# A change to a kernel

A Trainium2 kernel in raw Bass. Each change is traced through the code before it is run; then its result is given, and at the end why.

## The inputs

From the reference program:

~~~python
D_MODEL = 2048
BATCH = 1
SEQ = 256
DEPTH = 1
HEAD_DIM = 128
A_HEADS = 12
DILATED_PATTERNS = ((128, 1), (512, 4), (2048, 16))
B_HEADS = 8
M_HEADS = 4
M_HEAD_DIM = 256
MEM_LEN = 256
A_WIDTH = A_HEADS * HEAD_DIM
B_WIDTH = B_HEADS * HEAD_DIM
M_WIDTH = M_HEADS * M_HEAD_DIM
N_BRANCH = 3
BLK = 128
REL_BUCKETS = 32
REL_MAX_DIST = 2048
EPS = 1e-6
IN_WIDTHS = (A_WIDTH, A_WIDTH, A_WIDTH, A_WIDTH,
             B_WIDTH, B_WIDTH, B_WIDTH, B_WIDTH, B_HEADS,
             M_WIDTH, M_WIDTH, N_BRANCH * D_MODEL)
IN_COLS = 4 * A_WIDTH + 4 * B_WIDTH + B_HEADS + 2 * M_WIDTH + N_BRANCH * D_MODEL
kernel_name = "hybrid_gated_dilated_fox_memory_block"
_drawn_inputs = setup_inputs
def setup_inputs(seed: int = 0) -> dict:
    key = jax.random.key(seed)
    ks = jax.random.split(key, 20)
    f32 = jnp.float32
    def gain(k, shape):
        return 1.0 + 0.02 * jax.random.normal(k, shape, f32)
    return {
        "x": jax.random.normal(ks[0], (BATCH, SEQ, D_MODEL), f32),
        "mem": jax.random.normal(ks[1], (BATCH, MEM_LEN, D_MODEL), f32),
        "norm_g": gain(ks[2], (DEPTH, D_MODEL)),
        "mem_norm_g": gain(ks[3], (DEPTH, D_MODEL)),
        "w_in": jax.random.normal(ks[4], (DEPTH, D_MODEL, IN_COLS), f32) * D_MODEL ** -0.5,
        "b_forget": jnp.linspace(2.0, 6.0, B_HEADS, dtype=f32)[None]
                    + 0.1 * jax.random.normal(ks[5], (DEPTH, B_HEADS), f32),
        "b_gate": 0.02 * jax.random.normal(ks[6], (DEPTH, N_BRANCH, D_MODEL), f32),
        "rel_bias": 0.1 * jax.random.normal(ks[7], (REL_BUCKETS, A_HEADS), f32),
        "q_norm_a": gain(ks[8], (DEPTH, HEAD_DIM)),
        "k_norm_a": gain(ks[9], (DEPTH, HEAD_DIM)),
        "q_norm_b": gain(ks[10], (DEPTH, HEAD_DIM)),
        "k_norm_b": gain(ks[11], (DEPTH, HEAD_DIM)),
        "q_norm_m": gain(ks[12], (DEPTH, M_HEAD_DIM)),
        "k_norm_m": gain(ks[13], (DEPTH, M_HEAD_DIM)),
        "w_mem_kv": jax.random.normal(ks[14], (DEPTH, D_MODEL, 2 * M_WIDTH), f32) * D_MODEL ** -0.5,
        "w_proj_a": jax.random.normal(ks[15], (DEPTH, A_WIDTH, D_MODEL), f32) * A_WIDTH ** -0.5,
        "w_proj_b": jax.random.normal(ks[16], (DEPTH, B_WIDTH, D_MODEL), f32) * B_WIDTH ** -0.5,
        "w_proj_m": jax.random.normal(ks[17], (DEPTH, M_WIDTH, D_MODEL), f32) * M_WIDTH ** -0.5,
        "w_out": jax.random.normal(ks[18], (DEPTH, D_MODEL, D_MODEL), f32) * D_MODEL ** -0.5,
    }
def setup_inputs(seed=0):
    import zlib
    import numpy as np
    out = dict(_drawn_inputs(seed))
    spreads = {}
    factors = {'norm_g': 8.0,
     'mem_norm_g': 8.0,
     'b_gate': 8.0,
     'rel_bias': 8.0,
     'q_norm_a': 8.0,
     'k_norm_a': 8.0,
     'q_norm_b': 8.0,
     'k_norm_b': 8.0,
     'q_norm_m': 8.0,
     'k_norm_m': 8.0}
    for name, (base, spread) in spreads.items():
        noise = np.random.default_rng([zlib.crc32(name.encode()), seed]).standard_normal(out[name].shape)
        drawn = base * np.exp(spread * noise) if base else spread * noise
        out[name] = __import__('jax').numpy.asarray(drawn.astype(out[name].dtype))
    for name, factor in factors.items():
        out[name] = (out[name] * factor).astype(out[name].dtype)
    return out
~~~

## The kernel

This version passes the check below. Parts that the changes do not touch are left out, as marked.

~~~python
import math
import numpy as np
import concourse.bass as bass
from concourse import mybir
from concourse.alu_op_type import AluOpType as ALU
F32 = mybir.dt.float32
F32R = mybir.dt.float32r
ACT = mybir.ActivationFunctionType
AX = mybir.AxisListType
P = 128
D = 2048
S = 256
TT = S // P
KT = D // P
CW = 512
A_HEADS, B_HEADS, M_HEADS, HD, MD = 12, 8, 4, 128, 256
# ... lines 17 to 23 left out
LK = 4
X_COLS = (0, 256, 512, 1024, 1536, 2048)
U_X = (None, None, 1, 3, 5)
U_SUMX = ((4, 0, 1024), (6, 1024, 512), (7, 1536, 512)), ((3, 0, 1024), (5, 1024, 512), (7, 1536, 512))
UK = 2
RING = 4
CU = KT // UK
BODY_U = 4 * CU
PROJ_K = (MW // P, AW // P, BW // P)
MERGE_U = 3 * CU + sum(PROJ_K) // UK
M_GROUPS = MW // CW
A_GROUPS = AW // CW
B_GROUPS = BW // CW
AB_GROUPS = A_GROUPS + B_GROUPS
GROUPS = M_GROUPS + AB_GROUPS
# ... lines 39 to 51 stand in the diff
U_TURN = (15, 23)
U_SCALE = 22
U_BIAS = 28
# ... lines 55 to 57 left out
U_PROBT = 9
U_PCOPY = 14
# ... lines 60 to 71 left out
def fixed(n, value):
    return isinstance(n, int) and n == value
def hybrid_block(nc, x, mem, norm_g, mem_norm_g, w_in, b_forget, b_gate, rel_bias,
# ... lines 75 to 78 left out
    hT = [sb("hT_hi", [P, KT, S], F32R), sb("hT_lo", [P, KT, S], F32R)]
    mT = [sb("mT_hi", [P, KT, S], F32R), sb("mT_lo", [P, KT, S], F32R)]
    ozT = [sb("ozT_hi", [P, sum(PROJ_K), S], F32R), sb("ozT_lo", [P, sum(PROJ_K), S], F32R)]
    raw = sb("w_raw", [P, RING, LK, CW])
    whi = sb("w_hi", [P, RING, UK, CW], F32R)
    wlo = sb("w_lo", [P, RING, UK, CW], F32R)
    group = sb("group", [P, 8 * 1024])
    def part(at, n):
        return group[:, at:at + n]
# ... lines 88 to 92 left out
    probs = part(5120, 4 * SEG).rearrange("p (h c) -> p h c", h=4)
    probs_m = part(5120, 1024).rearrange("p (h t c) -> p h t c", h=2, t=TT)
    bias = part(5120 + 4 * SEG, 4 * SEG).rearrange("p (h c) -> p h c", h=4)
    squares32 = part(5120 + 4 * SEG, 1024)
# ... lines 97 to 109 stand in the diff
    res = [r.rearrange("p (t c) -> p t c", t=TT) for r in res]
    cst = sb("cst", [P, P + S + S])
    ident = cst[:, 0:P]
    tri = cst[:, P:P + S]
    causal = cst[:, P + S:P + 2 * S]
    oh = sb("oh", [33, SEG])
    rel = sb("rel", [33, A_HEADS])
    dvec = oh[0:A_HEADS, :]
    gains = sb("gains", [P, 8])
# ... lines 119 to 127 stand in the diff
    half = sb("half", [P, 8])
    gx = sb("gx", [P, KT])
    gm = sb("gm", [P, KT])
# ... lines 131 to 133 left out
    rsx = sb("rsx", [P, 4])
# ... lines 135 to 144 left out
    crow_dram = nc.dram_tensor("forget_sums", (B_HEADS, S), F32, kind="Internal").ap()
    bias_dram = nc.dram_tensor("bias_tiles", (AB_GROUPS, P, 4, SEG), F32, kind="Internal").ap()
    turn_dram = [nc.dram_tensor(f"turned_{n}", (P, 4, 256), F32, kind="Internal").ap() for n in ("q", "k", "oz")]
    prob_dram = {k: nc.dram_tensor("turned_probs_" + k, (P, 4, n * 32), F32, kind="Internal").ap()
                 for k, n in prob_blocks.items()}
    acc = [[nc.alloc_psum_tensor(f"acc{c}{t}", [P, CW], F32) for t in range(TT)] for c in range(2)]
    side = [nc.alloc_psum_tensor(f"side{i}", [P, CW], F32) for i in range(4)]
    x_banks = side + acc[1] + side[0:2]
# ... lines 153 to 159 stand in the diff
    hi_done, lo_done, unit_used = sem("hi_done"), sem("lo_done"), sem("unit_used")
# ... lines 161 to 167 stand in the diff
    m_turned, m_out, m_in = sem("m_turned"), sem("m_out"), sem("m_in")
    squares, sums, means, roots = sem("squares"), sem("sums"), sem("means"), sem("roots")
    turned, turn_out = sem("turned"), sem("turn_out")
    prob_turned, prob_out, prob_in = sem("prob_turned"), sem("prob_out"), sem("prob_in")
    qT_in, kT_in, q_scaled = sem("qT_in"), sem("kT_in"), sem("q_scaled")
    z_tanh, gains_set = sem("z_tanh"), sem("gains_set")
    bias_in, bias_out, forget_out = sem("bias_in"), sem("bias_out"), sem("forget_out")
    gb_in, gate_tanh = sem("gb_in"), sem("gate_tanh")
# ... lines 176 to 184 stand in the diff
    x_c = x.rearrange("b (t p) d -> (b p) t d", p=P)
    w_in_v = w_in.rearrange("l (k p) n -> (l p) k n", p=P)
# ... lines 187 to 191 left out
    def body_chunks(kind, b):
        if kind == "m":
            return [(w_in_v[:, :, M0:], b * CW), (w_kv_v, b * CW), (w_kv_v[:, :, MW:], b * CW),
                    (w_in_v[:, :, M0 + MW:], b * CW)]
# ... lines 196 to 214 stand in the diff
                    for k in range(0, tiles, LK):
                        slot = i % RING
                        if i >= RING:
# ... lines 218 to 237 stand in the diff
                        if before is None and i == 4:
                            mem_half(1)
                            sp.dma_start(cst[:, P:], consts[:, P:]).then_inc(cst_in, 16)
                        if beside is not None:
                            beside(i)
                        i += 1
            def spread(dram, tile, signal):
                for i in range(4):
                    rows = slice(32 * i, 32 * i + 32)
                    sp.dma_start(dram[:, i].rearrange("(j p) n -> p j n", j=4),
                                 tile[rows].rearrange("p (j n) -> p j n", j=4)).then_inc(signal, 16)
            def gather(tile, dram, signal):
                sp.dma_start(tile, dram.rearrange("p i n -> p (i n)")).then_inc(signal, 16)
            def turn_write(norm, w):
                sp.wait_ge(turned, norm + 1)
# ... lines 253 to 261 left out
            def prob_turn(kind, a, i):
                if i == L_PROBT:
                    sp.wait_ge(prob_turned, a + 1)
                    spread(prob_dram[kind], prob_squares[kind], prob_out)
                if i == L_PROBT + 1:
                    sp.wait_ge(prob_out, 64 * a + 64)
                    gather(prob_squares[kind], prob_dram[kind], prob_in)
# ... lines 269 to 306 left out
            def merge(n, first, u0, before):
                c = (n - first) * CW
                views = [(w_in_v[:, :, G0 + i * D:], KT) for i in (2, 0, 1)]
# ... lines 310 to 315 stand in the diff
                loads([(w[:, :, first * CW:], c, tiles) for w, tiles in views], u0, before, beside)
            m0 = GROUPS * BODY_U
            merge(0, 0, m0, 2 * CU)
            with sp.Fori(1, NCH) as n:
# ... lines 320 to 322 left out
        def _(pool):
            pool.memset(half[:], -0.5).then_inc(pre["half"], 1)
            pool.wait_ge(pre["half"], 1)
            pool.memset(rel[32:33, :], 1.0).then_inc(pre["rel"], 1)
            pool.wait_ge(pre["rel"], 1)
            pool.wait_ge(pre["meanx"], 1)
            pool.tensor_tensor(rsx[:, 0:2], msx[:, 0:2], half[:, 0:2], ALU.pow).then_inc(pre["rootx"], 1)
            for i in range(2 * M_GROUPS):
                pool.wait_ge(means, i + 1)
                pool.tensor_tensor(rs[:, 0:4], ms[:, 0:4], half[:, 0:4], ALU.pow).then_inc(roots, 1)
                if i == 0:
                    pool.wait_ge(pre["meanm"], 1)
                    pool.wait_ge(pre["rootx"], 1)
                    pool.tensor_tensor(rsx[:, 2:4], msx[:, 2:4], half[:, 0:2], ALU.pow).then_inc(pre["rootm"], 1)
            with pool.Fori(2 * M_GROUPS, 2 * GROUPS) as i:
                pool.wait_ge(means, i + 1)
                pool.tensor_tensor(rs[:], ms[:], half[:], ALU.pow).then_inc(roots, 1)
        @block.scalar
        def _(act):
# ... lines 342 to 349 stand in the diff
                    act.wait_ge(unit_used, u0 + s - RING + 1)
                elif not fixed(u0, 0):
# ... lines 352 to 359 stand in the diff
                for i, (g, w) in enumerate(((q_norm_a, 1), (k_norm_a, 1), (q_norm_b, 1), (k_norm_b, 1),
                                            (q_norm_m, 2), (k_norm_m, 2))):
                    col = i if w == 1 else 4 + 2 * (i - 4)
                    act.dma_start(gains[:, col:col + w], g.rearrange("l (h p) -> p (l h)", p=P))\
                       .then_inc(small_in, 16)
            act.dma_start(rel[0:32, :], rel_bias).then_inc(small_in, 16)
            act.dma_start(oh[:], onehot).then_inc(small_in, 16)
            act.dma_start(bf[:], b_forget.to_broadcast([P, B_HEADS])).then_inc(small_in, 16)
            def tokens_hi(j):
                act.wait_ge(pre["gx"], 1)
# ... lines 370 to 377 stand in the diff
                act.dma_start(bias_dram[g, :, :, d0:d0 + n].rearrange("p h c -> h p c"), src).then_inc(bias_out, 16)
            def beside_first(s):
                for i, (u, c0, n) in enumerate(U_SUMX[0]):
                    if s == u:
# ... lines 382 to 389 stand in the diff
                if s == 1:
                    with nc.allow_non_contiguous_dma(reason="eight columns, once"):
                        act.dma_start(wf[:], w_in_v[:, :, F0:F0 + B_HEADS]).then_inc(wf_in, 16)
                for r in range(2):
                    for j in range(4):
                        if s == 8 + 3 * r + j // 2:
                            act.wait_ge(pre["mTp"], 4 * r + j + 1)
                            for i in range(2):
                                k = 8 * r + 2 * j + i
                                o = act.activation(mT[0][:, k], side[j][:, i * S:(i + 1) * S], ACT.Copy,
                                                   scale=gm[:, k:k + 1])
                            o.then_inc(pre["mT_hi"], 1)
                if s == 9:
                    act.wait_ge(wf_in, 16)
                    act.activation(wf_hi, wf[:], ACT.Copy).then_inc(pre["wf_hi"], 1)
# ... lines 405 to 422 left out
                if s in U_CROW:
                    i = U_CROW.index(s)
                    act.wait_ge(*((turn_out, 64 * 2) if i else (pre["crow_out"], 16)))
                    rows = crow_dram[4 * i:4 * i + 4].rearrange("(o h) c -> o h c", o=1)
# ... lines 427 to 450 left out
            def scale_q(kind, g):
# ... lines 452 to 460 left out
                if kind == "m":
                    for i in range(2):
                        o = act.activation(blocks[:, i::2], landed[:, i::2], ACT.Copy,
                                           scale=gq[:, AB_GROUPS + i:AB_GROUPS + i + 1])
# ... lines 465 to 486 left out
            def split_oz(k0, a, t):
                act.wait_ge(oz_in, 16 * a + 16)
                act.wait_ge(pre["fb"], 1)
                dst = ozT[0][:, bass.ds(k0, 4), t * P:(t + 1) * P].rearrange("p b (i s) -> p b i s", i=4)
                act.activation(dst, oz_landed[:, t], ACT.Copy).then_inc(oz_hi, 1)
            def attention(kind, a, k0, s):
                if s in U_PROBS:
                    exps(kind, a, U_PROBS.index(s))
                if s in U_SPLIT:
                    split_oz(k0, a, U_SPLIT.index(s))
            def body(kind, g, b, lc, attn):
                u0 = g * BODY_U
# ... lines 499 to 539 left out
            def merged_split(n, t):
                act.wait_ge(m_in, 16 * n + 16)
                act.wait_ge(unit_used, M_GROUPS * BODY_U)
                dst = mT[0][:, bass.ds(4 * n, 4), t * P:(t + 1) * P].rearrange("p b (i s) -> p b i s", i=4)
# ... lines 544 to 579 left out
            u0 = m0 + NCH * MERGE_U
            act.wait_ge(chunk_taken, 2 * (4 * GROUPS + 6 * NCH - 1))
            for n in range(NCH):
                act.dma_start(res[n], x_c[:, :, n * CW:(n + 1) * CW]).then_inc(res_in, 16)
            for s in range(NCH * CU):
# ... lines 585 to 587 left out
                if s >= CU and s % CU == 5:
                    n = s // CU - 1
                    act.wait_ge(chunk_taken, 2 * (4 * GROUPS + 6 * NCH + n + 1))
                    act.dma_start(out_v[:, :, n * CW:(n + 1) * CW], res[n]).then_inc(out_sem, 16)
            for t in range(TT):
                act.wait_ge(chunk_taken, 2 * (4 * GROUPS + 6 * NCH + NCH - 1) + t + 1)
                act.dma_start(out_v[:, t, (NCH - 1) * CW:], res[NCH - 1][:, t]).then_inc(out_sem, 16)
            act.wait_ge(out_sem, 16 * (NCH + 1))
# ... lines 596 to 601 stand in the diff
            def chain(name, n, ins):
                ins.then_inc(pre[name], 1)
                dve.wait_ge(pre[name], n)
            def token_squares(i, c0, n):
                dve.wait_ge(pre["xT"], (c0 + n) // 256)
                xr = x_sb[:, 1, c0:c0 + n]
                dve.tensor_tensor_reduce(out=xr, in0=xr, in1=xr, scale=1.0, scalar=0.0, op0=ALU.mult,
# ... lines 609 to 617 stand in the diff
            def norm_sums(g, norm, kind):
                heads, dim = (4, HD) if kind == "ab" else (2, MD)
                dve.wait_ge(squares, 2 * norm + 2)
# ... lines 621 to 651 left out
            def logits(kind, a, step):
                dve.wait_ge(scores_done, 2 * a + step + 1)
# ... lines 654 to 658 left out
                dve.wait_ge(pv_done, 2 * a)
                dve.wait_ge(oz_out, 64 * a)
                dve.memset(spare[:, step:step + 1], 0.0)
                for h in (2 * step, 2 * step + 1):
                    for i, c0, n in ((2 * h, 0, 2 * P), (2 * h + 1, 2 * P, P)):
                        o = dve.tensor_tensor_reduce(out=probs[:, h, c0:c0 + n], in0=side[h][:, c0:c0 + n],
                                                     in1=bias[:, h, c0:c0 + n], scale=1.0, scalar=3e38,
                                                     op0=ALU.add, op1=ALU.min, accum_out=rmin[:, i:i + 1])
                o.then_inc(logits_done, 1)
            def turn_probs(kind, a):
# ... lines 669 to 674 stand in the diff
                dve.wait_ge(prob_in, 16 * a + 16)
# ... lines 676 to 689 stand in the diff
                dve.reciprocal(inv[:, 0:n], den[:, 0:n]).then_inc(inv_done, 1)
                dve.wait_ge(inv_done, a + 1)
# ... lines 692 to 695 left out
            def gate_output(kind, a, step):
                dve.wait_ge(pv_done, 2 * a + step + 1)
                dve.wait_ge(rden_done, a + 1)
                dve.wait_ge(chunk_taken, 8 * a + 8)
                for j in range(2):
                    for t in range(TT):
                        if kind == "m":
                            if j:
                                continue
                            i, c0, n, ps = 2 * step + t, step * MD, MD, side[step][:, t * MD:(t + 1) * MD]
                        else:
                            h = 2 * step + j
                            i, c0, n = 2 * h + 1 - t, h * HD, HD
# ... lines 709 to 717 left out
                              silz.rearrange("p t (b j s) -> p (t b) j s", b=4, j=4)).then_inc(oz_turned, 1)
            def split_oz(k0, a, t):
# ... lines 720 to 735 stand in the diff
                if s == U_OZT:
                    turn_oz(a)
                if s in U_SPLIT:
                    split_oz(k0, a, U_SPLIT.index(s))
            def forget_bias(i):
# ... lines 741 to 745 left out
                o.then_inc(pre["fbias"], 1)
                dve.wait_ge(pre["fbias"], 2 * i + 1)
# ... lines 748 to 752 left out
            def beside_first(s):
# ... lines 754 to 756 left out
                if s == 8:
                    dve.wait_ge(pre["sumx0"], 3)
                    dve.wait_ge(pre["sumx1"], 3)
                    dve.reduce_sum(ssx[:, 0:2], sqx[:], AX.X).then_inc(pre["sumx"], 1)
                    dve.wait_ge(pre["sumx"], 1)
                    dve.tensor_scalar(msx[:, 0:2], ssx[:, 0:2], 1.0 / D, EPS, ALU.mult, ALU.add)\
                       .then_inc(pre["meanx"], 1)
                    dve.wait_ge(small_in, 16 * 9)
                    for i in range(AB_GROUPS):
                        c = 0 if i < A_GROUPS else 2
                        dve.scalar_tensor_tensor(gq[:, i:i + 1], gains[:, c:c + 1], -HD ** -0.5,
# ... lines 768 to 774 stand in the diff
                if s == 13:
                    dve.wait_ge(pre["rootx"], 1)
                    dve.tensor_scalar(hrx[:], rsx[:, 0:2], 0.5, None, ALU.mult).then_inc(pre["halfx"], 1)
                if s == 9:
                    dve.wait_ge(pre["wf_hi"], 1)
                    dve.tensor_tensor(wf_lo, wf[:], wf_hi.bitcast(F32), ALU.subtract).then_inc(pre["wf_lo"], 1)
                for r in range(2):
                    for j in range(4):
                        if s == 8 + 3 * r + j // 2:
                            dve.wait_ge(pre["mT_hi"], 4 * r + j + 1)
                            for i in range(2):
                                k = 8 * r + 2 * j + i
                                o = dve.scalar_tensor_tensor(mT[1][:, k], side[j][:, i * S:(i + 1) * S],
                                                             gm[:, k:k + 1], mT[0][:, k].bitcast(F32),
                                                             ALU.mult, ALU.subtract)
# ... lines 790 to 801 stand in the diff
                if s == 18:
                    dve.wait_ge(pre["e"], 1)
                    dve.tensor_scalar(ls[4][:], ls[3][:], 1.0, None, ALU.add).then_inc(pre["u"], 1)
                if s == 20:
                    dve.wait_ge(pre["ln"], 1)
                    chain("log1p", 1, dve.tensor_scalar(ls[1][:], ls[4][:], -1.0, None, ALU.add))
                    chain("log1p", 2, dve.tensor_tensor(ls[2][:], ls[3][:], ls[1][:], ALU.subtract))
                    chain("log1p", 3, dve.reciprocal(ls[6][:], ls[4][:]))
                    chain("log1p", 4, dve.tensor_tensor(ls[1][:], ls[2][:], ls[6][:], ALU.mult))
                    chain("log1p", 5, dve.tensor_tensor(ls[2][:], ls[1][:], ls[5][:], ALU.add))
                    chain("log1p", 6, dve.tensor_scalar(ls[6][:], ls[0][:], 0.0, None, ALU.min))
                    chain("log1p", 7, dve.tensor_tensor(ls[7][:], ls[6][:], ls[2][:], ALU.subtract))
                    dve.tensor_copy(ls[3][:], ls[7][:]).then_inc(pre["lf"], 1)
                if s == 23:
                    dve.wait_ge(pre["ccol"], 1)
                    dve.tensor_copy(ccol[:].rearrange("p t h -> p (t h)"), side[0][:, 0:TT * B_HEADS])\
                       .then_inc(pre["ccol_sb"], 1)
                    dve.tensor_copy(cT, side[1][0:B_HEADS, 0:S]).then_inc(pre["crow_sb"], 1)
# ... lines 820 to 825 left out
            def body(kind, g, attn, b=None):
                u0 = g * BODY_U
# ... lines 828 to 862 left out
            dve.tensor_copy(gm[:], acc[0][1][:, KT:2 * KT]).then_inc(pre["gx"], 1)
# ... lines 864 to 869 left out
            c0 = 4 * GROUPS
# ... lines 871 to 883 left out
            def merged_split(n, t):
                dve.wait_ge(m_hi, 2 * n + t + 1)
                hi, lo = (o[:, bass.ds(4 * n, 4), t * P:(t + 1) * P].rearrange("p b (i s) -> p b i s", i=4) for o in mT)
                dve.tensor_tensor(lo, oz_landed[:, t], hi.bitcast(F32), ALU.subtract).then_inc(m_lo, 1)
            def last_split(n, bank):
                dve.wait_ge(m_hi, 2 * n + bank + 1)
                tiles = slice(4 * n + 2 * bank, 4 * n + 2 * bank + 2)
                dve.tensor_tensor(mT[1][:, tiles], side[bank][:].rearrange("p (k s) -> p k s", k=2),
                                  mT[0][:, tiles].bitcast(F32), ALU.subtract).then_inc(m_lo, 1)
            def merge(n, attn):
                u0, c = m0 + n * MERGE_U, c0 + 6 * n
                for s in range(MERGE_U):
                    lo(u0, s)
                    if attn:
# ... lines 898 to 904 stand in the diff
                        if s == U_MERGEDT:
                            turn_merged(n - 1)
                        if s in U_MERGED_SPLIT:
                            merged_split(n - 1, U_MERGED_SPLIT.index(s))
                    for i in range(3):
                        for t in range(TT):
                            if s == 8 * i + 10 + t:
                                dve.wait_ge(unit_used, u0 + (i + 1) * CU)
                                dve.wait_ge(gb_in, 48 * n + 48)
                                if attn:
                                    dve.wait_ge(scores_done if i < 2 else pv_done, 2 * GROUPS)
# ... lines 916 to 939 left out
            u0 = m0 + NCH * MERGE_U
# ... lines 941 to 960 left out
        def _(pe):
            def passes(s, x_pair, k, j, t, banks, first, last):
                tok = slice(t * P, (t + 1) * P)
                hi, lo = x_pair[0][:, k + j, tok], x_pair[1][:, k + j, tok]
                pe.matmul(banks[t][:], hi, whi[:, s % RING, j], start=first and j == 0, stop=False)
# ... lines 966 to 973 stand in the diff
                        o = passes(s, x_pair, k, j, t, banks, first, last)
                o.then_inc(unit_used, 1)
            def chunk_free(c):
                pe.wait_ge(chunk_taken, 2 * c - 2)
            def transposes(banks, src, done):
                for blk in range(4):
                    for t in range(TT):
                        c0 = (blk % 2) * S + t * P
# ... lines 982 to 984 left out
            def scores(kind, a, step):
                pe.wait_ge(q_scaled, a + 1)
                pe.wait_ge(kT_in, 16 * a + 16)
                if fixed(a, 0):
                    pe.wait_ge(pre["crow_sb"], 1)
                else:
                    pe.wait_ge(oz_done, 2 * a)
                if kind == "m":
                    for t in range(TT):
                        for i in range(2):
                            o = pe.matmul(side[step][:, t * S:(t + 1) * S], qT[:, t, 2 * step + i],
                                          kT[:, :, 2 * step + i], start=i == 0, stop=i == 1)
                else:
                    for h in (2 * step, 2 * step + 1):
# ... lines 999 to 1016 stand in the diff
                bank = side[step]
                if kind == "m":
# ... lines 1019 to 1022 left out
                else:
                    for j in range(2):
                        h = 2 * step + j
                        cols = slice(h * HD, (h + 1) * HD)
                        pe.matmul(bank[:, j * S + P:(j + 1) * S], probs[:, h, 0:P], v_sb[:, 0, cols],
                                  start=True, stop=False)
                        pe.matmul(bank[:, j * S + P:(j + 1) * S], probs[:, h, P:2 * P], v_sb[:, 1, cols],
                                  start=False, stop=True)
# ... lines 1031 to 1042 stand in the diff
            def tokens_T(b):
                pe.wait_ge(x_in[b], 16)
                for j in range(X_COLS[b] // 256, X_COLS[b + 1] // 256):
                    if j >= 6:
                        pe.wait_ge(pre["x_lo"], 2 * (j - 5))
                    for i in range(2):
                        for t in range(TT):
                            k = 2 * j + i
                            c0 = i * S + t * P
                            o = pe.transpose(x_banks[j][:, c0:c0 + P], x_sb[:, t, k * P:(k + 1) * P], ident)
                    o.then_inc(pre["xT"], 1)
            def keep_clock(n):
                for _ in range(n):
                    pe.transpose(acc[0][0][:, 0:P], ident, ident)
            pe.wait_ge(ident_in, 16)
            keep_clock(4)
# ... lines 1059 to 1068 stand in the diff
                if s in (7, 10):
                    r = (7, 10).index(s)
                    pe.wait_ge(mem_in[r], 16)
                    pe.wait_ge(*((pre["mT_lo"], 4) if r else (pre["x_lo"], KT)))
                    for k in range(8 * r, 8 * r + 8):
                        bank = side[(k % 8) // 2]
                        for t in range(TT):
                            c0 = (k % 2) * S + t * P
                            o = pe.transpose(bank[:, c0:c0 + P], mem_sb[:, t, k * P:(k + 1) * P], ident)
                        if k % 2:
                            o.then_inc(pre["mTp"], 1)
                if s == 12:
# ... lines 1081 to 1090 stand in the diff
                    pe.wait_ge(pre["rel"], 1)
                    pe.matmul(side[2][0:A_HEADS, 0:SEG], rel[:], oh[:], start=True, stop=True)\
                      .then_inc(pre["dvec"], 1)
# ... lines 1094 to 1101 stand in the diff
                    pe.wait_ge(cst_in, 16)
                    pe.wait_ge(pre["lf"], 1)
                    pe.matmul(side[0][:, 0:B_HEADS], tri[:, 0:P], ls[7][:, 0], start=True, stop=True)
# ... lines 1105 to 1107 left out
                    pe.matmul(side[1][0:B_HEADS, P:S], ls[7][:, 1], tri[:, 0:P], start=False, stop=True)\
                      .then_inc(pre["ccol"], 1)
            def body(kind, g, attn):
                u0 = g * BODY_U
# ... lines 1112 to 1131 left out
            c0 = 4 * GROUPS
            def merge(n, attn):
                u0, c = m0 + n * MERGE_U, c0 + 6 * n
                s = 0
                chunks = [(hT, 0, KT)] * 3 + [(ozT, OZ_M, PROJ_K[0]), (ozT, OZ_A, PROJ_K[1]), (ozT, OZ_B, PROJ_K[2])]
                for w, (pair, k0, tiles) in enumerate(chunks):
# ... lines 1138 to 1144 stand in the diff
                        s += 1
            merge(0, ("ab", GROUPS - 1, OZ_A + 4 * (AB_GROUPS - 1)))
            with pe.Fori(1, NCH) as n:
                merge(n, None)
            u0, c = m0 + NCH * MERGE_U, c0 + 6 * NCH
# ... lines 1150 to 1201 left out
~~~

## The check

Each version is built for the chip and then run in the instruction-level simulator with its race detector on. The run must end, and the outputs must be finite and agree with the reference within bounds. A version can fail by a data race, a semaphore race, a deadlock, NaN or inf, wrong values, a read of memory that it has not written, or a refusal by the build. The simulator fills memory that was never written with NaN and refuses most reads of bytes that still belong to an earlier tile. The race detector takes semaphore waits and drains, with what follows from them, as order. Queue order serves between TensorE's matmuls and transposes, except in the row-tile case below; on another engine it does not order a compute instruction's write after an earlier compute instruction's read, whatever the distance. It also counts as data races, when nothing orders them, two engines on one PSUM bank and 32-partition quadrant, reads included; two matmuls from different row tiles of one tiling mode into one bank and quadrant; and two Pool instructions in which different Q7 cores both read or both write the same 16 partitions, the cores being counted from each operand's start partition. A wait on an engine's compute instruction covers its earlier compute instructions. Most reads of SBUF or PSUM bytes last written under another tensor's name are refused, padding included.

## Change 1, to the kernel above

~~~diff
--- before.py
+++ after.py
@@ -39,13 +39,11 @@
 NCH = D // CW
 OZ_M, OZ_A, OZ_B = 0, PROJ_K[0], PROJ_K[0] + PROJ_K[1]
 SEG = 3 * P
-S_SCORES = (0, 1)
-S_PROBT = (9, 10)
+S_SCORES = 1
 S_PV = 14
 U_Z = (2, 3)
 U_LOGITS = (3, 5)
 U_PROBS = (4, 6)
-U_COPY = (12, 13)
 U_OZ = (17, 18)
 U_SQ = (10, 18)
 U_NORM = (13, 21)
@@ -97,13 +95,16 @@
     prob_blocks = {"m": 4 * TT, "ab": 4 * 3}
     prob_flat = {k: part(5120, n * P) for k, n in prob_blocks.items()}
     prob_squares = {k: part(5120 + 4 * SEG, n * P) for k, n in prob_blocks.items()}
+    prob_blocks["last"], prob_flat["last"], prob_squares["last"] = 4 * 3, prob_flat["ab"], part(0, 4 * SEG)
     oz_squares = part(5120, 1024)
     oz_landed = part(3 * 1024, 1024).rearrange("p (i t b s) -> p t b i s", i=4, t=TT, b=4)
+    gx_rows, gm_rows = part(0, P)[0:KT], part(P, P)[0:KT]
+    x_sb = part(2 * D, 2 * D).rearrange("p (t d) -> p t d", t=TT)
     mem_sb = part(0, 2 * D).rearrange("p (t c) -> p t c", t=TT)
     waste = part(3 * D, D)
-    fbT = part(5120, S)[0:B_HEADS]
+    fbT = part(5120, S)[0:2 * B_HEADS]
     cT = part(5120, S)[0:B_HEADS]
-    gates = [part(1024 * i, 1024).rearrange("p (t c) -> p t c", t=TT) for i in range(3)]
+    gates = [part(at, 1024).rearrange("p (t c) -> p t c", t=TT) for at in (4096, 1024, 2048)]
     merged, product = silz, qn
     gate_b = part(5120 + 4 * SEG, 3 * CW).rearrange("p (i c) -> p i c", i=3)
     res = [part(0, 1024), part(1024, 1024), part(5120, 1024), part(5120 + 4 * SEG, 1024)]
@@ -119,9 +120,8 @@
     gq = sb("gq", [P, AB_GROUPS + 2])
     gcur = sb("gcur", [P, 1])
     wf = sb("wf", [P, KT, B_HEADS])
-    gx_rows, gm_rows = part(0, P)[0:KT], part(P, P)[0:KT]
-    x_sb = part(2 * D, 2 * D).rearrange("p (t d) -> p t d", t=TT)
-    wf_hi, wf_lo = (o[:, 0, 0:KT * B_HEADS].rearrange("p (k h) -> p k h", k=KT) for o in ozT)
+    wf_both = ozT[0][:, 0, 0:KT * 2 * B_HEADS].rearrange("p (k h) -> p k h", k=KT)
+    wf_hi, wf_lo = wf_both[:, :, 0:B_HEADS], wf_both[:, :, B_HEADS:]
     bf = sb("bf", [P, B_HEADS])
     ls = [sb(f"ls{i}", [P, TT, B_HEADS]) for i in range(8)]
     ccol = sb("ccol", [P, TT, B_HEADS])
@@ -153,7 +153,7 @@
     sem = nc.alloc_semaphore
     load_in = [sem(f"load_in{i}") for i in range(RING)]
     x_in = [sem(f"x_in{i}") for i in range(len(U_X))]
-    first_half_in = [sem(f"first_half_in{i}") for i in range(2)]
+    first_tile_in, first_half_in = [sem(f"first_tile_in{i}") for i in range(UK)], sem("first_half_in")
     g_in, mem_in = sem("g_in"), [sem(f"mem_in{i}") for i in range(2)]
     ident_in, cst_in = sem("ident_in"), sem("cst_in")
     small_in, wf_in = sem("small_in"), sem("wf_in")
@@ -161,7 +161,7 @@
     tail_done = sem("tail_done")
     chunk_taken = sem("chunk_taken")
     scores_done, logits_done, probs_done = sem("scores_done"), sem("logits_done"), sem("probs_done")
-    probT_done, probT_copied, pv_done = sem("probT_done"), sem("probT_copied"), sem("pv_done")
+    probT_copied, pv_done = sem("probT_copied"), sem("pv_done")
     inv_done, rden_done, oz_done = sem("inv_done"), sem("rden_done"), sem("oz_done")
     oz_turned, oz_out, oz_in = sem("oz_turned"), sem("oz_out"), sem("oz_in")
     oz_hi, oz_lo = sem("oz_hi"), sem("oz_lo")
@@ -176,9 +176,9 @@
     mixed, mergedT_done, m_hi, m_lo = sem("mixed"), sem("mergedT_done"), sem("m_hi"), sem("m_lo")
     res_in, out_sem = sem("res_in"), sem("out_sem")
     pre = {n: sem("pre_" + n) for n in (
-        "half rel gains gxT gx sumx0 sumx1 sumx meanx rootx halfx xT x_hi x_lo wf_hi wf_lo dvec dvec_sb dvec_out "
+        "half rel gains gxT gx sumx0 sumx1 sumx meanx rootx halfx xT x_hi x_lo wf_hi wf_lo dvec dvec_sb dvec_out w_hi w_lo "
         "summ meanm rootm mTp mT_hi mT_lo "
-        "fbT fbT_sb fb v0 v1 vneg e u ln log1p lf ccol ccol_sb crow_sb crow_out crow_in0 crow_in1 fbias").split()}
+        "fbT fbT_sb fb vb v0 v1 vneg e u ln log1p lf ccol ccol_sb crow_sb crow_out crow_in0 crow_in1 fbias").split()}
     x_v = x.rearrange("b (t p) d -> (b p) t d", p=P)
     mem_v = mem.rearrange("b (t p) d -> (b p) t d", p=P)
     out_v = out.rearrange("b (t p) d -> (b p) t d", p=P)
@@ -196,19 +196,21 @@
         if kind == "a":
             return [(w_in_v[:, :, i * AW:], b * CW) for i in range(4)]
         return [(w_in_v[:, :, B0 + i * BW - A_GROUPS * CW:], b * CW) for i in range(4)]
+    def x_cols(b):
+        return slice(X_COLS[b], X_COLS[b + 1])
     block = nc.Block()
     with block as block:
         @block.sync
         def _(sp):
             sp.dma_start(ident, consts[:, 0:P]).then_inc(ident_in, 16)
+            sp.dma_start(gx_rows, norm_g.rearrange("l (k p) -> (l k) p", p=P)).then_inc(g_in, 16)
             def load(view, col, k, slot):
                 sp.dma_start(raw[:, slot], view[:, k:k + LK, bass.ds(col, CW)]).then_inc(load_in[slot], 16)
             def mem_half(i):
                 cols = slice(i * D // 2, (i + 1) * D // 2)
                 sp.dma_start(mem_sb[:, :, cols], mem_v[:, :, cols]).then_inc(mem_in[i], 16)
-            def x_block(b):
-                cols = slice(X_COLS[b], X_COLS[b + 1])
-                sp.dma_start(x_sb[:, :, cols], x_v[:, :, cols]).then_inc(x_in[b], 16)
+            def sp_x(b):
+                sp.dma_start(x_sb[:, :, x_cols(b)], x_v[:, :, x_cols(b)]).then_inc(x_in[b], 16)
             def loads(chunks, u0, before, beside=None):
                 i = 0
                 for view, col, tiles in chunks:
@@ -218,20 +220,22 @@
                             sp.wait_ge(lo_done, u0 + 2 * (i - RING) + 2)
                         elif before is not None:
                             sp.wait_ge(lo_done, u0 + 2 * (last_use(slot, before) - before) + 2)
-                        if before is None and i < 2:
-                            for b in range(2):
-                                tiles_b = slice(UK * b, UK * b + UK)
-                                sp.dma_start(raw[:, slot, tiles_b], view[:, k:k + LK][:, tiles_b, bass.ds(col, CW)])\
-                                  .then_inc((first_half_in[i], load_in[slot])[b], 16)
-                                if i == 0 and b == 0:
-                                    x_block(0)
-                                    x_block(1)
-                                elif b:
-                                    x_block(i + 2)
+                        if before is None and i == 0:
+                            for j in range(UK):
+                                sp.dma_start(raw[:, 0, j], view[:, j, bass.ds(col, CW)]).then_inc(first_tile_in[j], 16)
+                            sp_x(1)
+                            sp.dma_start(raw[:, 0, UK:], view[:, UK:LK, bass.ds(col, CW)]).then_inc(load_in[0], 16)
+                            sp_x(2)
+                        elif before is None and i == 1:
+                            sp.dma_start(raw[:, 1, 0:UK], view[:, k:k + UK, bass.ds(col, CW)])\
+                              .then_inc(first_half_in, 16)
+                            sp.dma_start(raw[:, 1, UK:], view[:, k + UK:k + LK, bass.ds(col, CW)])\
+                              .then_inc(load_in[1], 16)
+                            sp_x(3)
                         else:
                             load(view, col, k, slot)
                         if before is None and i == 2:
-                            x_block(4)
+                            sp_x(4)
                         if before is None and i == 3:
                             sp.wait_ge(pre["gx"], 1)
                             mem_half(0)
@@ -310,6 +314,7 @@
                 views += [(w_pm, PROJ_K[0]), (w_pa, PROJ_K[1]), (w_pb, PROJ_K[2])]
                 def beside(i):
                     if fixed(n, 0):
+                        prob_turn("last", GROUPS - 1, i)
                         oz_turn(GROUPS - 1, i)
                     else:
                         merged_turn(n - 1, i)
@@ -342,8 +347,14 @@
             def hi(u0, s, lc, before=BODY_U):
                 ld = s // 2
                 slot = ld % RING
-                if fixed(u0, 0) and s in (0, 2):
-                    act.wait_ge(first_half_in[s // 2], 16)
+                if fixed(u0, 0) and s == 0:
+                    for j in range(UK):
+                        act.wait_ge(first_tile_in[j], 16)
+                        act.activation(whi[:, 0, j], raw[:, 0, j], ACT.Copy)\
+                           .then_inc(hi_done if j else pre["w_hi"], 1)
+                    return
+                if fixed(u0, 0) and s == 2:
+                    act.wait_ge(first_half_in, 16)
                 else:
                     act.wait_ge(load_in[slot], 16 * lc[slot] + 16 * (ld // RING + 1))
                 if s >= RING:
@@ -352,8 +363,8 @@
                     act.wait_ge(unit_used, u0 + last_use(s, before) - before + 1)
                 act.activation(whi[:, s % RING], raw[:, slot, UK * (s % 2):UK * (s % 2) + UK], ACT.Copy)\
                    .then_inc(hi_done, 1)
-            for rows, g in ((gx_rows, norm_g), (gm_rows, mem_norm_g)):
-                act.dma_start(rows, g.rearrange("l (k p) -> (l k) p", p=P)).then_inc(g_in, 16)
+            act.dma_start(x_sb[:, :, x_cols(0)], x_v[:, :, x_cols(0)]).then_inc(x_in[0], 16)
+            act.dma_start(gm_rows, mem_norm_g.rearrange("l (k p) -> (l k) p", p=P)).then_inc(g_in, 16)
             act.wait_ge(pre["half"], 1)
             act.activation(spare[:, 0:1], half[:, 0:1], ACT.Tanh)
             with nc.allow_non_contiguous_dma(reason="vectors of a few hundred words, once"):
@@ -370,8 +381,8 @@
                 act.wait_ge(pre["xT"], j + 1)
                 for i in range(2):
                     k = 2 * j + i
-                    o = act.activation(hT[0][:, k], x_banks[j][:, i * S:(i + 1) * S], ACT.Copy, scale=gx[:, k:k + 1])
-                o.then_inc(pre["x_hi"], 1)
+                    act.activation(hT[0][:, k], x_banks[j][:, i * S:(i + 1) * S], ACT.Copy, scale=gx[:, k:k + 1])\
+                       .then_inc(pre["x_hi"], 1)
             def gather_bias(g, piece):
                 c0, n, d0 = ((0, 2 * P, 0), (P, P, 2 * P))[piece]
                 src = bass.AP(rel_dram.tensor, g * 4 * SEG + P - 1 + c0, [[SEG, 4], [-1, P], [1, n]])
@@ -382,8 +393,8 @@
                         act.wait_ge(pre["xT"], (c0 + n) // 256)
                         xr = x_sb[:, 0, c0:c0 + n]
                         act.activation(xr, xr, ACT.Square, accum_out=sqx[:, 0, i:i + 1]).then_inc(pre["sumx0"], 1)
-                if s in (12, 13):
-                    t = s - 12
+                if s in (13, 14):
+                    t = s - 13
                     act.wait_ge(*(pre["summ"], t) if t else (pre["sumx1"], 3))
                     act.activation(waste, mem_sb[:, t], ACT.Square, accum_out=ssx[:, 2 + t:3 + t])\
                        .then_inc(pre["summ"], 1)
@@ -596,6 +607,12 @@
         @block.vector
         def _(dve):
             def lo(u0, s):
+                if fixed(u0, 0) and s == 0:
+                    for j in range(UK):
+                        dve.wait_ge(*((hi_done, 1) if j else (pre["w_hi"], 1)))
+                        dve.tensor_tensor(wlo[:, 0, j], raw[:, 0, j], whi[:, 0, j].bitcast(F32), ALU.subtract)\
+                           .then_inc(lo_done if j else pre["w_lo"], 1)
+                    return
                 dve.wait_ge(hi_done, u0 + s + 1)
                 dve.tensor_tensor(wlo[:, s % RING], raw[:, (s // 2) % RING, UK * (s % 2):UK * (s % 2) + UK],
                                   whi[:, s % RING].bitcast(F32), ALU.subtract).then_inc(lo_done, 1)
@@ -609,9 +626,9 @@
                                          op1=ALU.add, accum_out=sqx[:, 1, i:i + 1]).then_inc(pre["sumx1"], 1)
             def tokens_lo(j):
                 dve.wait_ge(pre["gx"], 1)
-                dve.wait_ge(pre["x_hi"], j + 1)
                 for i in range(2):
                     k = 2 * j + i
+                    dve.wait_ge(pre["x_hi"], k + 1)
                     dve.scalar_tensor_tensor(hT[1][:, k], x_banks[j][:, i * S:(i + 1) * S], gx[:, k:k + 1],
                                              hT[0][:, k].bitcast(F32), ALU.mult, ALU.subtract)\
                        .then_inc(pre["x_lo"], 1)
@@ -669,6 +686,8 @@
                 dve.wait_ge(probs_done, 2 * a + 2)
                 if fixed(a, 0):
                     dve.wait_ge(forget_out, 16 * B_GROUPS)
+                elif fixed(a, GROUPS - 1):
+                    dve.wait_ge(scores_done, 2 * GROUPS)
                 dve.transpose(prob_squares[kind].rearrange("p (j n s) -> p n j s", j=4, s=32),
                               prob_flat[kind].rearrange("p (n j s) -> p n j s", j=4, s=32)).then_inc(prob_turned, 1)
             def order_probs(kind, a):
@@ -676,14 +695,6 @@
                 dve.tensor_copy(prob_flat[kind].rearrange("p (n i s) -> p n i s", i=4, s=32),
                                 prob_squares[kind].rearrange("p (i n s) -> p n i s", i=4, s=32))\
                    .then_inc(probT_copied, 2)
-            def copy_probT(kind, a, step):
-                dve.wait_ge(probT_done, step + 1)
-                if kind == "m":
-                    o = dve.tensor_copy(probs_m[:, step].rearrange("p t c -> p (t c)"), side[step][:])
-                else:
-                    for h in (2 * step, 2 * step + 1):
-                        o = dve.tensor_copy(probs[:, h], side[h][:, 0:SEG])
-                o.then_inc(probT_copied, 1)
             def half_inverse(kind, a):
                 n = 8 if kind == "ab" else 4
                 dve.wait_ge(probs_done, 2 * a + 2)
@@ -720,16 +731,13 @@
                 dve.wait_ge(oz_hi, 2 * a + t + 1)
                 hi, lo = (o[:, bass.ds(k0, 4), t * P:(t + 1) * P].rearrange("p b (i s) -> p b i s", i=4) for o in ozT)
                 dve.tensor_tensor(lo, oz_landed[:, t], hi.bitcast(F32), ALU.subtract).then_inc(oz_lo, 1)
-            def attention(kind, a, k0, s, last=False):
+            def attention(kind, a, k0, s):
                 if s in U_LOGITS:
                     logits(kind, a, U_LOGITS.index(s))
-                if s == U_PROBT and not last:
-                    turn_probs(kind, a)
-                if s == U_PCOPY and not last:
-                    order_probs(kind, a)
-                if s in U_COPY and last:
-                    copy_probT(kind, a, U_COPY.index(s))
-                if s == U_COPY[1] + 1:
+                if s == U_PROBT:
+                    turn_probs("last" if fixed(a, GROUPS - 1) else kind, a)
+                if s == U_PCOPY:
+                    order_probs("last" if fixed(a, GROUPS - 1) else kind, a)
                     half_inverse(kind, a)
                 if s in U_OZ:
                     gate_output(kind, a, U_OZ.index(s))
@@ -768,7 +776,7 @@
                                                  gains[:, c + 1:c + 2], ALU.mult, ALU.mult)
                     dve.scalar_tensor_tensor(gq[:, AB_GROUPS:], gains[:, 4:6], -MD ** -0.5, gains[:, 6:8],
                                              ALU.mult, ALU.mult).then_inc(pre["gains"], 1)
-                if s == 14:
+                if s == 15:
                     dve.wait_ge(pre["summ"], TT)
                     dve.tensor_scalar(msx[:, 2:4], ssx[:, 2:4], 1.0 / D, EPS, ALU.mult, ALU.add)\
                        .then_inc(pre["meanm"], 1)
@@ -790,12 +798,17 @@
                             o.then_inc(pre["mT_lo"], 1)
                 if s == 14:
                     dve.wait_ge(pre["fbT"], 1)
-                    dve.tensor_copy(fbT, side[0][0:B_HEADS, 0:S]).then_inc(pre["fbT_sb"], 1)
+                    dve.tensor_copy(fbT, side[0][0:2 * B_HEADS, 0:S]).then_inc(pre["fbT_sb"], 1)
                 if s == 16:
                     dve.wait_ge(pre["fb"], 1)
+                    both = side[1][:, 0:TT * 2 * B_HEADS].rearrange("p (t w h) -> p t w h", t=TT, w=2)
                     for t in range(TT):
-                        o = dve.scalar_tensor_tensor(ls[0][:, t], side[1][:, t * B_HEADS:(t + 1) * B_HEADS],
-                                                     rsx[:, t:t + 1], bf[:], ALU.mult, ALU.add)
+                        o = dve.scalar_tensor_tensor(ls[1][:, t], both[:, t, 1], rsx[:, t:t + 1], bf[:],
+                                                     ALU.mult, ALU.add)
+                    chain("vb", 1, o)
+                    for t in range(TT):
+                        o = dve.scalar_tensor_tensor(ls[0][:, t], both[:, t, 0], rsx[:, t:t + 1], ls[1][:, t],
+                                                     ALU.mult, ALU.add)
                     chain("v0", 1, o)
                     chain("v1", 1, dve.tensor_scalar(ls[1][:], ls[0][:], -1.0, None, ALU.mult))
                     dve.tensor_tensor(ls[2][:], ls[0][:], ls[1][:], ALU.min).then_inc(pre["vneg"], 1)
@@ -898,7 +911,7 @@
                         for t in range(TT):
                             if s == U_Z[t] + 1:
                                 silu(attn[1], t)
-                        attention(*attn, s, last=True)
+                        attention(*attn, s)
                     else:
                         if s in (2, 3):
                             mix_last(n - 1, s - 2, c - 1)
@@ -966,8 +979,13 @@
                 pe.matmul(banks[t][:], hi, wlo[:, s % RING, j], start=False, stop=False)
                 return pe.matmul(banks[t][:], lo, whi[:, s % RING, j], start=False, stop=last and j == UK - 1)
             def unit(u0, s, x_pair, k, banks, first, last):
-                pe.wait_ge(lo_done, u0 + s + 1)
+                if not fixed(u0 + s if isinstance(u0, int) else u0, 0):
+                    pe.wait_ge(lo_done, u0 + s + 1)
                 for j in range(UK):
+                    if isinstance(u0, int) and u0 + s == 0:
+                        if j:
+                            tokens_T(1)
+                        pe.wait_ge(*((lo_done, 1) if j else (pre["w_lo"], 1)))
                     if isinstance(u0, int) and u0 + s < CU:
                         pe.wait_ge(pre["x_lo"], k + j + 1)
                     for t in range(TT):
@@ -999,18 +1017,6 @@
                         pe.matmul(side[h][:, 0:S], qT[:, 1, h], kT[:, :, h], start=True, stop=True)
                         o = pe.matmul(side[h][:, S:SEG], qT[:, 0, h], kT[:, 0, h], start=True, stop=True)
                 o.then_inc(scores_done, 1)
-            def probT(kind, a, step):
-                pe.wait_ge(probs_done, 2 * a + step + 1)
-                if kind == "m":
-                    for t in range(TT):
-                        for k in range(TT):
-                            c0 = (2 * t + k) * P
-                            o = pe.transpose(side[step][:, c0:c0 + P], probs_m[:, step, t, k * P:(k + 1) * P], ident)
-                else:
-                    for h in (2 * step, 2 * step + 1):
-                        for c0 in range(0, SEG, P):
-                            o = pe.transpose(side[h][:, c0:c0 + P], probs[:, h, c0:c0 + P], ident)
-                o.then_inc(probT_done, 1)
             def pv(kind, a, step):
                 pe.wait_ge(probT_copied, 2 * a + step + 1)
                 pe.wait_ge(chunk_taken, 8 * a + 6)
@@ -1031,12 +1037,10 @@
                         o = pe.matmul(bank[:, j * S:j * S + P], probs[:, h, 2 * P:], v_sb[:, 0, cols],
                                       start=True, stop=True)
                 o.then_inc(pv_done, 1)
-            def attention(kind, a, k0, s, last=False):
-                for step in range(2):
-                    if s == S_SCORES[step]:
-                        scores(kind, a, step)
-                    if s == S_PROBT[step] and last:
-                        probT(kind, a, step)
+            def attention(kind, a, k0, s):
+                if s == S_SCORES:
+                    scores(kind, a, 0)
+                    scores(kind, a, 1)
                 if s == S_PV:
                     pv(kind, a, 0)
                     pv(kind, a, 1)
@@ -1059,10 +1063,9 @@
             pe.wait_ge(g_in, 32)
             pe.transpose(acc[0][1][:, 0:KT], gx_rows, ident[0:KT, 0:KT])
             pe.transpose(acc[0][1][:, KT:2 * KT], gm_rows, ident[0:KT, 0:KT]).then_inc(pre["gxT"], 1)
-            for b in range(2):
-                keep_clock((8, 4)[b])
-                tokens_T(b)
-            keep_clock(8)
+            keep_clock(4)
+            tokens_T(0)
+            keep_clock(10)
             def beside_first(s):
                 if s in U_X:
                     tokens_T(U_X.index(s))
@@ -1081,10 +1084,10 @@
                     pe.wait_ge(pre["mT_lo"], 8)
                     pe.wait_ge(pre["wf_lo"], 1)
                     for k in range(KT):
-                        dst = side[0][0:B_HEADS, 0:S]
-                        pe.matmul(dst, wf_hi[:, k], hT[0][:, k], start=k == 0, stop=False)
-                        pe.matmul(dst, wf_hi[:, k], hT[1][:, k], start=False, stop=False)
-                        o = pe.matmul(dst, wf_lo[:, k], hT[0][:, k], start=False, stop=k == KT - 1)
+                        pe.matmul(side[0][0:2 * B_HEADS, 0:S], wf_both[:, k], hT[0][:, k], start=k == 0, stop=False,
+                                  skip_group_check=True)
+                        o = pe.matmul(side[0][0:B_HEADS, 0:S], wf_hi[:, k], hT[1][:, k], start=False,
+                                      stop=k == KT - 1, skip_group_check=True)
                     o.then_inc(pre["fbT"], 1)
                 if s == 13:
                     pe.wait_ge(small_in, 16 * 9)
@@ -1094,8 +1097,8 @@
                 if s == 15:
                     pe.wait_ge(pre["fbT_sb"], 1)
                     for t in range(TT):
-                        o = pe.transpose(side[1][:, t * B_HEADS:(t + 1) * B_HEADS], fbT[:, t * P:(t + 1) * P],
-                                         ident[0:B_HEADS, 0:B_HEADS])
+                        o = pe.transpose(side[1][:, 2 * t * B_HEADS:2 * (t + 1) * B_HEADS],
+                                         fbT[:, t * P:(t + 1) * P], ident[0:2 * B_HEADS, 0:2 * B_HEADS])
                     o.then_inc(pre["fb"], 1)
                     pe.wait_ge(pre["dvec_sb"], 1)
                 if s == 22:
@@ -1138,7 +1141,7 @@
                     chunk_free(c + w)
                     for k in range(0, tiles, UK):
                         if attn:
-                            attention(*attn, s, last=True)
+                            attention(*attn, s)
                             if w >= 3 and k == 0:
                                 pe.wait_ge(oz_lo, 2 * (M_GROUPS, M_GROUPS + A_GROUPS, GROUPS)[w - 3])
                         unit(u0, s, pair, k0 + k, acc[w % 2], k == 0, k == tiles - UK)
~~~

### Trace

1. Hunks in order.
- Constants: `S_SCORES` becomes 1; `S_PROBT` and `U_COPY` go.
- Layout: a "last" kind with squares at `part(0, 1536)`. `gates[0]` moves from 0 to 4096. `fbT` becomes 16 partitions. `gx_rows`, `gm_rows` and `x_sb` are defined earlier with the same addresses.
- `wf_both`: both halves in `ozT[0]` tile 0.
- Semaphores: `first_tile_in` (2), one `first_half_in`, `w_hi`, `w_lo`, `vb`; `probT_done` goes.
- SP: `gx_rows` load, first two tiles sent on separate semaphores, x blocks reordered, `prob_turn("last")` in merge 0.
- ACT: `hi` of unit 0 per tile, x block 0 and `gm_rows` loads, `x_hi` per tile, memory squares at 13 and 14.
- DVE: `lo` of unit 0, `x_hi` waits, last-group turn, mean at 15, two-part forget bias.
- PE: `tokens_T(1)` inside unit 0, `probT` removed, scores together, forget matmuls with 16 rows.

2. First loads. At i=0 the SP sends `raw[:, 0, 0]` and `raw[:, 0, 1]` on separate semaphores, then tiles 2:4 on `load_in[0]`. ACT unit 0 waits for each tile's 16; unit 1 waits for `load_in[0]`, with 16 to meet. Load 1 gives `first_half_in` 16 for unit 2 and `load_in[1]` 16 for unit 3. Full counts with one load each, so no wait can be met by a different increment. `g_in` receives two DMAs from two queues, but the printed wait is 32, their total.

3. Does unit 0 hand over completely? ACT raises `w_hi` for tile 0 and `hi_done` for tile 1. DVE raises `w_lo`, then `lo_done` to 1. PE skips the general wait only for `u0 + s` equal to 0, then waits `w_lo` at j=0 and `lo_done` 1 at j=1. For a loop-register `u0`, `fixed(u0, 0)` is false and the old wait stays. Slot 0 is refilled after `lo_done` 2, and `whi` slot 0 is rewritten at s=4 after `unit_used` 1. The counts agree.

4. x tiles. Block 0 is columns 0:256, tiles 0 and 1, which unit 0 needs as `x_lo` 1 and 2. `tokens_T(1)` runs before j=1 and supplies tiles 2 and 3 for unit 1. Block 2 is turned at s=1, tiles 4 to 7, for unit 2. `x_hi` now counts tiles and `tokens_lo` waits k + 1, which fits. The side-bank reuse at j=6 waits `x_lo` 2, tiles 0 and 1, correct since `x_lo` already counted tiles. `gx`/`gm` are read from `acc[0][1]` before `gx` rises, and the first unit's `x_lo` wait follows `gx`.

5. Can startup deadlock? PE j=0 needs `w_lo` and `x_lo` 1, and only then issues the second `xT`. If ACT called `tokens_hi(1)` before `hi` of unit 0, or DVE called `tokens_lo(1)` before `lo`, a cycle would close. Those calls are in left-out lines. The printed definitions do not force such an order; this remains the open risk.

6. Forget projection. `wf_both` takes 16 x 16 = 256 words, exactly one ozT tile. The k=0 matmul with start writes 16 partitions by 256 columns. The second adds `wf_hi` times low tokens to partitions 0:8, where the first has set the bits. Partitions 8:16 hold `wf_lo` times high tokens. The three products match the old ones. PSUM bits are per quadrant and column, and only one start clears them, so no partial sum is lost. `skip_group_check` is set for both shapes.

7. Transposing gives 16 columns per t, 32 in all, and `both` reads w=0 high, w=1 low. `ls[1] = low*r + bf`, a wait on `vb`, `ls[0] = high*r + ls[1]`, a wait on `v0`, then `ls[1]` is rewritten. Each op has one PSUM input. ozT tile 0 is overwritten by ACT `split_oz` only after `fb`, and PE has read the weights by then.

8. Memory squares move to 13 and 14 while `waste` spans 6144 to 8192, over `squares32`. Can DVE work at s=15 overtake them? The wait on `summ` now sits at 15 too. A DVE `lo` for 15 waits `hi_done` 16, raised by ACT's `hi(15)`, later than its step-14 work; a wait on an engine's compute instruction covers its earlier compute instructions. With `lo` leading the step, as in the printed merge, that orders it. Pool raises `roots` for i=0 before waiting `meanm`, so DVE's step 13 cannot lock against step 15.

9. Last group, a = 6. DVE at 9 waits `probs_done` 14 and `scores_done` 14, then writes 0:1536. The query and key data read by scores are finished. SP waits `prob_turned` 7, spreads, waits `prob_out` 64*6+64 = 448, gathers; `prob_in` is 112 at DVE step 14. `order_probs` lifts `probT_copied` from 12 to 14; pv waits 13 and 14. `prob_blocks["last"]` is added before `prob_dram` is built, so the [128, 4, 384] DRAM tensor exists. Its own region leaves `gate_b` at 6656 untouched.

10. `gates[1]` at 1024:2048 overlaps those squares. Its DVE step 18 waits `unit_used` u0+16. PE unit 15 follows pv at 14, which waits `probT_copied`, so the squares have been read. The order holds without relying on the DVE queue.

11. `gates[0]` at 4096 is written at 10 after `scores_done`. What lives there? The lines are left out. It cannot be v if 2048 is v, as the `pv_done` wait for `gates[2]` suggests; silz there would be fatal, since step 17 still needs it. The q result written at step 13 of group 0, while `mem_sb` (0:4096) is still being read, fits 4096, making the alias `product`. Accesses by DVE five or more units apart are ordered through `lo_done`, `unit_used`, `hi_done`, which covers `mix_last` at 2 and 3 against 10, and the projection of 6 units.

12. Removed `probT` carried the PE wait on `probs_done`; DVE's `turn_probs` now waits for 2a+2 and pv follows it. Scores for step 0 at s=1 are only later, and logits begin at 3. `half_inverse` stays at 14.

13. Weighing: no printed line yields a fault. Riskiest is the alias of `gates[0]` at 4096 plus `tokens_T(1)` in unit 0, both touching unseen lines. The riskiest printed access, squares at 0:1536, is closed by `dve.wait_ge(scores_done, 2 * GROUPS)`. The forecast is a pass; a startup deadlock or a race at 4096 would be the alternatives.

Verdict before the run: it passes the check (chance of passing: 80 in 100).

### Result

The version failed with a data race.

~~~text
PsumBankConflict: PSUM bank conflict (core 0): DVE READ(side0) and the earlier Activation READ(side0) both use PSUM bank 4, partitions 0-31, and nothing orders them: the earlier instruction is Activation instruction #14 and engine DVE is only synchronized with Activation instructions through #13.
Prior Instruction I-901 : ACT Activation out=[dt.float32r@hT_hi_set+256:[[4096, 128], [1, 256]]] in=[dt.float32@side0_set+256:[[512, 128], [1, 256]], 0, dt.float32@gx_set+1:[[16, 128], [1, 1]], 0] func=ActivationFunctionType.Copy  update:S[pre_x_hi]++1
Current Instruction I-2236 : DVE TensorScalarPtr wait:S[pre_x_hi]>=1 out=[dt.float32r@hT_lo_set:[[4096, 128], [1, 256]]] in=[dt.float32@side0_set:[[512, 128], [1, 256]], dt.float32@gx_set:[[16, 128], [1, 1]], dt.float32@hT_hi_set:[[4096, 128], [1, 256]]] op0=AluOpType.mult reverse0=False op1=AluOpType.subtract reverse1=False apply_transpose=False is_tensor_scalar_addr=False is_scalar_tensor_tensor=True is_tensor_tensor_scan=False negate_second_output=False  update:S[pre_x_lo]++1
~~~

## Trying a fix

The message sets two reads of PSUM bank 4 against each other. Prior I-901 is ACT's `tokens_hi(0)` at k=1: `hT_hi_set+256`, `side0_set+256`. Current I-2236 is DVE's `tokens_lo(0)` at k=0, waiting `pre_x_hi` >= 1. The change raises `x_hi` once per tile and makes DVE wait `k + 1`. Count 1 comes from ACT's first tile, Activation #13, so #14 may still read columns 256:512 while DVE reads 0:256. Disjoint columns do not help: the bank and quadrant are shared. Before, one increment followed both tiles. DVE must therefore wait for both ACT reads of `x_banks[j]`, count `2 * j + 2`, before its first read. This holds for every j. Mending the DVE wait keeps the new per-tile counting; the other printed ACT and DVE pair, `mT_hi`, already rises after two tiles.

~~~diff
--- before.py
+++ after.py
@@ -629,5 +629,5 @@
                 for i in range(2):
                     k = 2 * j + i
-                    dve.wait_ge(pre["x_hi"], k + 1)
+                    dve.wait_ge(pre["x_hi"], 2 * j + 2)
                     dve.scalar_tensor_tensor(hT[1][:, k], x_banks[j][:, i * S:(i + 1) * S], gx[:, k:k + 1],
                                              hT[0][:, k].bitcast(F32), ALU.mult, ALU.subtract)\
~~~

ACT's two tiles of pair j raise `x_hi` to 2j + 2, so each DVE read follows both reads of that bank. ACT's second tile needs only `gx` and the `xT` it already has, so no cycle is added, and the total of 16 meets the last wait at j=7. What remains is what the first message may hide: the startup order in left-out lines, and `gates[0]` at 4096 over a buffer whose definition is left out. A pass is likelier than not. Chance of passing: 77 in 100.

The patched version passed the check.

The run shows that no second fault that the check finds lay behind the first; the patched version was not run on a chip. The patch cures the fault: both ACT reads of the bank precede both DVE reads. It gives up the finer handoff on the DVE side, since odd counts of `x_hi` are now awaited by no printed line. Giving a pair's tiles separate banks in PE, ACT and DVE alike could keep it. The remark on startup order and `gates[0]` rested on left-out lines.

## Why change 1 failed

Two engines may not use one PSUM bank and quadrant unordered, reads against reads included, even at disjoint columns. The rule is in the check and in the Trainium skill's PSUM page, where it is a hardware error with mostly wrong data for colliding readers, so on a chip the results could be wrong if the reads overlap. What protected these lines before was the wait `j + 1` on a count raised after both tiles.

The trace in hindsight. Step 4 went wrong. It wrote "`x_hi` now counts tiles and `tokens_lo` waits k + 1, which fits", checking only the data dependency on `hT[0][:, k]`. It assumed the count guarded nothing else, though the old wait also kept ACT and DVE out of one bank. `x_banks[j][:, i * S:(i + 1) * S]` in both functions, with [P, 512] banks, shows the two tiles sharing a bank; putting k=0 in would have shown the overlap.

Step 13's "no printed line yields a fault" was false, and the forecast of a pass failed with it. It named the `gates[0]` alias and `tokens_T(1)` as the riskiest accesses; neither is in the message. Step 5's deadlock doubt did not come about in the patched version, which passed with that PE order unchanged. Step 8's sentence "The wait on `summ` now sits at 15 too" is right, but it concerns SBUF and not this bank.

To carry over. When a change lets a wait on PSUM work be met earlier, as when a semaphore goes from one increment per bank to one per half bank, check that the earlier wait was not also keeping two engines, readers included, out of the same bank and quadrant.
